# A change to a kernel

A Trainium2 kernel in Tile. Each change is traced through the code before it is run; then its result is given, and at the end why.

## The inputs

From the reference program:

~~~python
D_MODEL = 1024
BATCH = 1
SEQ = 256
DEPTH = 2
N_A_LAYERS = DEPTH // 2
N_B_LAYERS = DEPTH - N_A_LAYERS
EPS = 1e-6
NEG_INF = -1e30
ROPE_THETA = 10000.0
GLA_HEADS = 4
GLA_DK = D_MODEL // (2 * GLA_HEADS)
GLA_DV = D_MODEL // GLA_HEADS
GLA_GATE_RANK = 16
GLA_TAU = 16.0
GLA_CHUNK = 64
GLA_IN = 2 * GLA_HEADS * GLA_DK + 2 * GLA_HEADS * GLA_DV + GLA_GATE_RANK
NSA_HEADS = 16
NSA_KV_HEADS = 4
NSA_GROUP = NSA_HEADS // NSA_KV_HEADS
NSA_HEAD_DIM = D_MODEL // NSA_HEADS
CMP_BLOCK = 32
CMP_STRIDE = 16
CMP_HIDDEN = 4 * NSA_HEAD_DIM
SEL_BLOCK = 64
SEL_TOPK = 16
WINDOW = 512
NSA_QCHUNK = 32
NSA_IN = NSA_HEADS * NSA_HEAD_DIM + 3 * NSA_HEADS
NSA_KV_OUT = 6 * NSA_KV_HEADS * NSA_HEAD_DIM
FORCE_SCORE = 1e4
FFN_DIM = 2816
CONV_WIDTH = 3
gather_blocks = jax.vmap(jax.vmap(lambda blocks, ix: blocks[ix]))
DEPTH_2 = 1
CHUNK = 64
N_META = 16
D_MIX = D_MODEL
M_HEADS = 4
M_HEAD_DIM = (D_MIX // 2) // M_HEADS
M_WIDTH = M_HEADS * M_HEAD_DIM
CONV_W = 4
F_HEADS = 8
def setup_inputs(seed=0):
    out = dict(first_inputs(seed))
    for name, value in second_inputs(seed + 1).items():
        if name != "x":
            out[name + "_2"] = value
    return out
def setup_inputs(seed=0):
    import zlib
    import numpy as np
    out = dict(_drawn_inputs(seed))
    spreads = {}
    factors = {'gla_norm': 3.693,
     'kv_norm': 8.0,
     'cmp_pe_k': 8.0,
     'cmp_pe_v': 6.925,
     'norm_mix_2': 4.118,
     'b_igate_2': 64.0,
     'm_out_norm_2': 21.805,
     'f_q_norm_2': 8.0,
     'f_k_norm_2': 8.0,
     'norm_ffn_2': 22.996}
    for name, (base, spread) in spreads.items():
        noise = np.random.default_rng([zlib.crc32(name.encode()), seed]).standard_normal(out[name].shape)
        drawn = base * np.exp(spread * noise) if base else spread * noise
        out[name] = __import__('jax').numpy.asarray(drawn.astype(out[name].dtype))
    for name, factor in factors.items():
        out[name] = (out[name] * factor).astype(out[name].dtype)
    return out
~~~

## The kernel

This version passes the check below. Parts that the changes do not touch are left out, as marked.

~~~python
from contextlib import ExitStack
import concourse.bass as bass
import concourse.tile as tile
from concourse import mybir
F32 = mybir.dt.float32
F32R = mybir.dt.float32r
BF = mybir.dt.bfloat16
I32 = mybir.dt.int32
U32 = mybir.dt.uint32
AF = mybir.ActivationFunctionType
ALU = mybir.AluOpType
AX = mybir.AxisListType.X
PSUM = bass.MemoryType.PSUM
D = 1024
KT = 8
T = 256
# ... lines 17 to 19 left out
NF = FF // 128
# ... lines 21 to 37 left out
def prep(inp):
# ... lines 39 to 49 left out
    A = {}
    p = np.arange(128)[:, None]
    c = np.arange(128)[None, :]
    P0 = Pack()
# ... lines 54 to 142 left out
class Net:
    RAW, SPL = 4, 4
    TT = ((0, 128), (128, 128))
    TM = ((0, NMETA), (NMETA, 128), (NMETA + 128, 128))
    def __init__(self, tc, A, at, stack):
        self.tc, self.nc, self.A, self.at = tc, tc.nc, A, at
        self.es = stack
        self.k = 0
        self.bg = []
# ... lines 152 to 156 left out
        self.pp = stack.enter_context(tc.tile_pool(name="ps", bufs=8, space=PSUM))
        self.ident = self.t(self.cp, [128, 128])
        self.neg = self.t(self.cp, [128, 8])
        self.nc.gpsimd.memset(self.ident, 0.0)
        self.nc.gpsimd.affine_select(self.ident, self.ident, pattern=[[-1, 128]], compare_op=ALU.not_equal, fill=1.0, base=0,
                                     channel_multiplier=1)
        self.nc.gpsimd.memset(self.neg, -0.5)
    def pool(self, name, stack=None, side=None):
        return (stack or self.es).enter_context(self.tc.tile_pool(name=name, bufs=1, side=side, reuse_waits="tile"))
    def t(self, pool, shape, dt=F32, tag=None, bufs=None):
        self.k += 1
        kw = {}
        if tag:
            kw["tag"] = tag
        if bufs:
            kw["bufs"] = bufs
        return pool.tile(shape, dt, name=f"{tag or 'v'}_{self.k}", **kw)
    def ps(self):
        self.k += 1
        return self.pp.tile([128, 512], F32, name=f"ps_{self.k}", tag="ps")
    def consts(self, name, pool):
        n = self.A[name].shape[1]
        t = self.t(pool, [128, n])
        self.nc.scalar.dma_start(t, self.A[name])
        self.ctiles[name] = t
    def cc(self, what, src="c0"):
        a, b = self.at[src][what]
        return self.ctiles[src][:, a:b]
    def tick(self, n=1):
        for _ in range(n):
            while self.bg:
                try:
                    next(self.bg[0])
                    break
                except StopIteration:
                    self.bg.pop(0)
# ... lines 193 to 195 left out
    def unit(self, ap):
        nc = self.nc
        raw = self.t(self.wp, [128, 1024], F32, tag="raw", bufs=self.RAW)
        nc.sync.dma_start(raw, ap)
        hi = self.t(self.wp, [128, 1024], F32R, tag="whi", bufs=self.SPL)
        nc.scalar.activation(hi, raw, AF.Copy)
        lo = self.t(self.wp, [128, 1024], F32R, tag="wlo", bufs=self.SPL)
        nc.vector.tensor_sub(lo, raw, hi.bitcast(F32))
        return hi, lo
    def split(self, hi, lo, src):
        self.nc.scalar.activation(hi, src, AF.Copy)
        self.nc.vector.tensor_sub(lo, src, hi.bitcast(F32))
    def mm3(self, o, lh, ll, rh, rl, first, last):
        nc = self.nc
        nc.tensor.matmul(o, lh, rh, start=first, stop=False)
        nc.tensor.matmul(o, lh, rl, start=False, stop=False)
        nc.tensor.matmul(o, ll, rh, start=False, stop=last)
    def unit_w(self, ap, xh, xl, n, o):
        hi, lo = self.unit(ap)
        for k in range(KT):
            s = slice(k * 128, (k + 1) * 128)
            self.mm3(o, hi[:, s], lo[:, s], xh[:, k, :n], xl[:, k, :n], k == 0, k == KT - 1)
    def gemm_w(self, units, xh, xl, n, evac, per=1, ticks=1):
# ... lines 219 to 226 left out
    def gemm_t(self, units, xh, xl, tt, evac):
        for g in range(units.shape[0] // 4):
            ps = [self.ps() for _ in tt]
            for u in range(4):
                hi, lo = self.unit(units[4 * g + u])
# ... lines 232 to 241 left out
        self.nc.gpsimd.tensor_scalar(r, v, scale, EPS, op0=ALU.mult, op1=ALU.add)
# ... lines 243 to 249 left out
        nc.vector.tensor_scalar(v, v, scale, EPS, op0=ALU.mult, op1=ALU.add)
# ... lines 251 to 260 left out
        self.rp = self.pool(f"right{self.k}", self.right, "right")
# ... lines 262 to 268 left out
    def xt(self, pool=None, n=T, tag="xt"):
        return [self.t(pool or self.ap, [128, KT, n], F32R, tag=tag + c, bufs=1) for c in "hl"]
    def turn_half(self, xn, hi, lo, k, at):
# ... lines 272 to 274 left out
        src = p.rearrange("p (k t) -> p k t", k=4)
        self.split(hi[:, k:k + 4, at:at + 128], lo[:, k:k + 4, at:at + 128], src)
    class Norm:
# ... lines 278 to 297 left out
        def scale(self, t, i):
# ... lines 299 to 307 left out
        def turn(self, t, g, i=0):
            _, hi, lo = self.dests[i]
# ... lines 310 to 346 left out
    class Residual:
        def __init__(self, net, units, xh, xl):
            self.n, self.units, self.xh, self.xl = net, units, xh, xl
            self.ps = None
            self.done = 0
        def prod(self, ps, t, u, un):
            hi, lo = un
            for j in range(2):
                k, s = 2 * u + j, slice(512 * j, 512 * j + 512)
                a = slice(t * 128, t * 128 + 128)
                self.n.mm3(ps[t], self.xh[:, k, a], self.xl[:, k, a], hi[:, s], lo[:, s], k == 0, k == KT - 1)
        def step(self):
            if not self.ps:
                self.ps = [self.n.ps() for _ in range(2)]
            un = self.n.unit(self.units[self.done])
            for t in range(2):
                self.prod(self.ps, t, self.done, un)
            self.done += 1
        def finish(self, nrm, fill=None):
            n = self.n
            while self.done < 4:
                self.step()
                n.tick()
            for t in range(2):
                n.add_half(nrm, t, 0, self.ps[t])
            ps = [n.ps() for _ in range(2)]
            un = []
            for u in range(4):
                un.append(n.unit(self.units[4 + u]))
                self.prod(ps, 0, u, un[u])
            n.add_half(nrm, 0, 1, ps[0])
            nrm.start(0)
            self.prod(ps, 1, 0, un[0])
            self.prod(ps, 1, 1, un[1])
            nrm.turn(0, 0)
            self.prod(ps, 1, 2, un[2])
            nrm.turn(0, 1)
            self.prod(ps, 1, 3, un[3])
            n.add_half(nrm, 1, 1, ps[1])
            nrm.start(1)
            nrm.turn(1, 0)
            nrm.turn(1, 1)
    def lead(self, units, xh, xl, tt):
        un = [self.unit(units[u]) for u in range(4)]
        ps = [self.ps() for _ in tt]
        def prod(i):
            a = slice(tt[i][0], tt[i][0] + 128)
            for u in range(4):
                for j in range(2):
                    k, s = 2 * u + j, slice(512 * j, 512 * j + 512)
                    self.mm3(ps[i], xh[:, k, a], xl[:, k, a], un[u][0][:, s], un[u][1][:, s], k == 0, k == KT - 1)
        for i in range(len(tt) - 1):
            prod(i)
        def rest():
            prod(len(tt) - 1)
            return ps
        return rest
# ... lines 404 to 411 left out
        self.xh, self.xl = self.xt(n=L2)
# ... lines 413 to 419 left out
    def gla(self):
        nc = self.nc
        with ExitStack() as es:
# ... lines 423 to 428 left out
            xh, xl = self.xh, self.xl
# ... lines 430 to 445 left out
            def decays():
                z = self.t(sp, [128, 4, T])
                mn = self.t(sp, [128, 4, T])
                for h2 in range(2):
                    pz = self.ps()
                    for j in range(2):
# ... lines 452 to 454 left out
                        nc.scalar.activation(z[:, h], zs, AF.Abs, bias=ba[:, h:h + 1])
                        nc.vector.tensor_scalar(mn[:, h], zs, ba[:, h:h + 1], 0.0, op0=ALU.add, op1=ALU.min)
                nc.scalar.activation(z, z, AF.Exp, scale=-1.0)
                nc.scalar.activation(z, z, AF.Ln, bias=1.0)
                nc.vector.tensor_sub(z, mn, z)
                for h in range(4):
                    nc.vector.tensor_tensor_scan(b[:, h], ones, z[:, h], 0.0, op0=ALU.mult, op1=ALU.add)
# ... lines 462 to 465 left out
            def decay(m):
                n = 512 // m
                e = E[m] = self.t(sp, [128, 1024])
                ev, bv = view(e, m), view(bf, m)
                r = bv[:, :, 0, m - 1:m].to_broadcast([128, n, m])
                nc.vector.tensor_sub(ev[:, :, 0], r, bv[:, :, 0])
                nc.vector.tensor_sub(ev[:, :, 1], bv[:, :, 1], r)
                nc.scalar.activation(e, e, AF.Exp, scale=1.0 / 16.0)
            def evac_a(i, p):
                if i == 0:
                    nc.vector.tensor_copy(aT, p[:16, :T])
                    self.bg.append(decays())
                    return
                w, h = divmod(i - 1, 4)
                if w == 0:
                    nc.scalar.activation(qk[:, 0, h], p[:, :T], AF.Copy)
                else:
                    nc.scalar.activation(qk[:, 1, h], p[:, :T], AF.Copy, scale=128.0 ** -0.5)
            self.gemm_w(self.A["gla_a"], xh, xl, T, evac_a)
# ... lines 485 to 490 left out
            oh, ol = self.xt(sp)
            ss = self.t(sp, [128, 8])
            def products(m):
# ... lines 494 to 514 left out
                else:
                    mask = self.cc(f"m{m}", "cg") if m else self.ident
                    for t in range(2):
                        p = self.ps()
                        for h in range(4):
                            s = slice(t * 128, t * 128 + 128)
                            nc.tensor.matmul(p[:, h * 128:(h + 1) * 128], kk[:, h, s], qq[:, h, s], start=True, stop=True)
                        nc.vector.copy_predicated(att[:, t * 4:t * 4 + 4], mask[:, None, :].bitcast(U32).to_broadcast([128, 4, 128]),
                                                  p.rearrange("p (h t) -> p h t", h=4))
            def attention():
# ... lines 525 to 538 left out
                po = {}
                for t in range(2):
                    for h2 in range(2):
                        p = po[t, h2] = self.ps()
                        for j in range(2):
# ... lines 544 to 549 left out
                            nc.scalar.activation(sq, o, AF.Square, accum_out=ss[:, t * 4 + h:t * 4 + h + 1])
                    yield
                r = self.root(sp, ss, 8, 1.0 / 256)
                for t in range(2):
                    for h in range(4):
                        s = slice(h * 256, (h + 1) * 256)
                        nc.vector.scalar_tensor_tensor(on[:, t, s], po[t, h // 2][:, (h % 2) * 256:(h % 2 + 1) * 256], r[:, t * 4 + h:t * 4 + h + 1],
                                                       gg[:, s], op0=ALU.mult, op1=ALU.mult)
                    yield
                for t in range(2):
                    nc.vector.tensor_mul(on[:, t, :512], on[:, t, :512], rg[:, t, :512])
                    self.turn_half(on[:, t, :512], oh, ol, 0, t * 128)
                    yield
            def evac_b(g, ps):
                for t in range(2):
                    s = slice((g % 2) * 512, (g % 2) * 512 + 512)
# ... lines 566 to 569 left out
            self.bg.append(attention())
            self.gemm_t(self.A["gla_b"], xh, xl, self.TT, evac_b)
            self.drain()
            for t in range(2):
                nc.vector.tensor_mul(on[:, t, 512:], on[:, t, 512:], rg[:, t, 512:])
                self.turn_half(on[:, t, 512:], oh, ol, 4, t * 128)
            nrm = self.Norm(self, self.x, [("ffn0", self.xh, self.xl)])
            self.Residual(self, self.A["gla_o"], oh, ol).finish(nrm)
    def ffn(self, l, after, lead):
        nc = self.nc
        with ExitStack() as es:
            sp = self.pool(f"ffn{l}", es)
# ... lines 582 to 584 left out
            def evac(i, p):
                if i == 0:
                    self.close_right()
                    nrm.append(after())
                u = self.t(sp, [128, 2, T], tag="u", bufs=3)
                for j in range(2):
                    w = cw[:, i, j]
                    o, s = u[:, j], p[:, j * T:(j + 1) * T]
                    nc.scalar.activation(o, s, AF.Identity, bias=w[:, 3:4], scale=w[:, 2:3])
                    nc.vector.scalar_tensor_tensor(o[:, 1:], s[:, :T - 1], w[:, 1:2], o[:, 1:], op0=ALU.mult, op1=ALU.add)
                    nc.vector.scalar_tensor_tensor(o[:, 2:], s[:, :T - 2], w[:, 0:1], o[:, 2:], op0=ALU.mult, op1=ALU.add)
# ... lines 596 to 598 left out
                self.split(gh[:, i], gl[:, i], sg)
            nrm = []
            self.gemm_w(self.A[f"up{l}"], self.xh, self.xl, T, evac, per=2)
            nrm = nrm[0]()
            ps = [[self.ps() for _ in range(2)] for _ in range(2)]
            def prod(f, t, g):
                hi, lo = un[f]
                s, w = slice(t * 128, t * 128 + 128), slice(512 * g, 512 * g + 512)
                self.mm3(ps[t][g], gh[:, f, s], gl[:, f, s], hi[:, w], lo[:, w], f == 0, f == NF - 1)
            un = {}
# ... lines 609 to 614 stand in the diff
                self.tick()
            last = range(NF - LAST, NF)
            for f in last:
                un[f] = self.unit(self.A[f"dn{l}"][f])
                prod(f, 0, 0)
            self.add_half(nrm, 0, 0, ps[0][0])
            for f in last:
# ... lines 622 to 624 left out
            for f in last:
# ... lines 626 to 628 left out
            prod(last[0], 1, 1)
            prod(last[1], 1, 1)
            nrm.turn(0, 1)
            prod(last[2], 1, 1)
            prod(last[3], 1, 1)
            self.add_half(nrm, 1, 1, ps[1][1])
            nrm.start(1)
            self.rest = lead()
# ... lines 637 to 659 stand in the diff
            nc.gpsimd.tensor_copy(bid, self.ident)
            xh, xl, kh, kl = self.xh, self.xl, self.kh, self.kl
            kc = self.t(sp, [128, 2, 2, 16])
            vc = self.t(sp, [16, 256])
            vblk = self.t(sp, [128, 8, 2, 64])
            nc.gpsimd.memset(kc, 0.0)
            nc.gpsimd.memset(vc, 0.0)
            kT = self.t(sp, [128, 2, 2, T])
            qT = self.t(sp, [128, 8, T])
            qr = self.t(sp, [128, 8, T])
# ... lines 670 to 676 stand in the diff
                u = self.t(sp, [128, 2, T], tag="rp", bufs=1)
                nc.vector.tensor_mul(u, p.rearrange("p (j t) -> p j t", j=2), cn("sin")[:, None, :].to_broadcast([128, 2, T]))
                nc.gpsimd.tensor_mul(dst, raw, cn("cos")[:, None, :].to_broadcast([128, 2, T]))
                nc.vector.tensor_add(dst, dst, u)
            def rope_later(*a):
                yield
                rope(*a)
                yield
            xs = {}
            def spread(n, raw):
                yield
                xx = xs[n] = [self.t(sp, [128, 520]) for i in range(2)]
                nc.gpsimd.memset(xx[1][:, 512:], 0.0)
                for e in range(2):
                    p = self.ps()
                    nc.tensor.matmul(p, cn(f"dup{e}"), raw.rearrange("p j t -> p (j t)"), start=True, stop=True)
                    src = p.rearrange("p (j b s u) -> p j b s u", j=2, b=16, u=2)
                    for par in range(2):
                        r = slice(64 * par, 64 * par + 64)
                        for i in range(2):
                            nc.vector.tensor_add(xx[i][:, :512].rearrange("p (j e b s) -> p j e b s", j=2, e=2, s=8)[r, :, e],
                                                 src[r, :, :, :, par],
                                                 cn(f"pe{n}")[r, 8 * i:8 * i + 8][:, None, None, :].to_broadcast([64, 2, 16, 8]))
                yield
            def compress(n):
# ... lines 702 to 723 stand in the diff
                    for u in range(2):
                        nc.tensor.matmul(p[:, :64], cn("w2k")[:, u * 128:(u + 1) * 128], gT[:, u], start=u == 0, stop=u == 1)
                    for par in range(2):
                        r = slice(64 * par, 64 * par + 64)
                        nc.vector.tensor_copy(kc[r, :, par, :15], p[r, :64].rearrange("p (j u n) -> p j u n", j=2, u=2)[:, :, par, :15])
                    yield
                    return
                for h in range(4):
                    for u in range(2):
                        nc.tensor.matmul(p[:15, h * 64:(h + 1) * 64], gT[:, u, h * 16:h * 16 + 15], cn("w2v")[:, u * 64:(u + 1) * 64],
                                         start=u == 0, stop=u == 1)
                nc.vector.tensor_copy(vc[:15], p[:15, :256])
                yield
                p = self.ps()
                nc.tensor.matmul(p[:, :256], cn("rep")[:16], vc, start=True, stop=True)
                for j in range(2):
                    nc.vector.tensor_mul(vblk[:, 4 * j:4 * j + 4],
# ... lines 741 to 747 stand in the diff
                self.bg.insert(0, spread("kv"[i], raw) if i < 2 else rope_later(kT[:, i - 2], raw))
                if i < 2:
                    self.bg.append(compress("kv"[i]))
            ps = self.rest()
            for t in range(2):
                nc.scalar.activation(vs[:, t], ps[t], AF.Copy)
            sec = self.nrm.second()
            self.bg.append(sec)
# ... lines 756 to 772 stand in the diff
                for i in range(2):
                    for g in range(2):
                        f = 2 * i + g
                        nc.tensor.matmul(pc[i][32 * f:32 * f + 32, :T], kc[:, j].rearrange("p u n -> p (u n)"), qT[:, 4 * j + f],
                                         start=True, stop=True, tile_position=(0, 32 * f))
                    a = slice(64 * i, 64 * i + 64)
                    nc.scalar.activation(ct[a], pc[i][a, :T], AF.Copy)
                yield
                p = self.ps()
                for t in range(2):
                    nc.tensor.transpose(p[:, t * 128:(t + 1) * 128], ct[:, t * 128:(t + 1) * 128], self.ident)
# ... lines 784 to 787 left out
                mk = lambda n: cn(n).rearrange("p (t n) -> p t n", t=2)[:, :, None].to_broadcast(full)
                mb = m[:, :, None].to_broadcast([128, 16, 16])
# ... lines 790 to 792 left out
                nc.scalar.activation(sc, sc, AF.Exp)
# ... lines 794 to 797 left out
                nc.vector.reciprocal(m, m)
                m3 = m.rearrange("p (t h) -> p t h", t=2)
                nc.vector.tensor_mul(m3, m3, gt[:, :, 8 * j:8 * j + 8])
                nc.vector.tensor_mul(flat, flat, mb)
                yield
                p = self.ps()
                for t in range(2):
# ... lines 805 to 884 stand in the diff
            def query(f):
                i, j = divmod(f, 2)
                if j == 0:
                    qp[i] = self.ps()
                self.unit_w(qu[f], xh, xl, T, qp[i][:, j * T:(j + 1) * T])
                if j:
                    q = qT[:, 2 * i:2 * i + 2]
                    nc.scalar.activation(q.rearrange("p j t -> p (j t)"), qp.pop(i), AF.Copy, scale=0.125)
            def ropes(i):
                rope(qr[:, 2 * i:2 * i + 2], qT[:, 2 * i:2 * i + 2])
            for f in range(4):
                query(f)
# ... lines 897 to 938 stand in the diff
            res.finish(nrm)
    def before_mix2(self):
        nc = self.nc
        self.open_right(["fin", "mix2"])
        meta = self.t(self.rp, [NMETA, D])
        nc.scalar.dma_start(meta, self.A["meta"])
        def make():
            ss = self.t(self.rp, [NMETA, 1])
            sq = self.t(self.rp, [NMETA, D])
            nc.scalar.activation(sq, meta, AF.Square, accum_out=ss)
            r = self.rstd(self.rp, ss, 1, 1.0 / D)
            nc.vector.scalar_tensor_tensor(sq, meta, r, self.gains["mix2"][:NMETA], op0=ALU.mult, op1=ALU.mult)
            p = self.ps()
            for k in range(KT):
                nc.tensor.transpose(p[:, k * NMETA:(k + 1) * NMETA], sq[:, k * 128:(k + 1) * 128], self.ident[:NMETA, :NMETA])
            self.split(self.xh[:, :, :NMETA], self.xl[:, :, :NMETA], p[:, :KT * NMETA].rearrange("p (k t) -> p k t", k=KT))
            return self.Norm2(self, self.x, [("mix2", self.xh, self.xl)], NMETA)
        return make
    def mix2(self):
        nc = self.nc
        cm = lambda n: self.cc(n, "cm")
        with ExitStack() as es:
            sp = self.pool("mix2", es)
            self.consts("cm", sp)
# ... lines 963 to 965 left out
            nc.gpsimd.tensor_copy(bid, self.ident)
# ... lines 967 to 969 left out
            nc.vector.scalar_tensor_tensor(gqk, cm("g_q"), 0.125, cm("g_k"), op0=ALU.mult, op1=ALU.mult)
            xh, xl = self.xh, self.xl
# ... lines 972 to 975 left out
            gT = self.t(sp, [128, 3, 128])
# ... lines 977 to 985 left out
            yh, yl = self.xt(sp)
            E = [self.t(sp, [128, 4, T]) for _ in range(3)]
            STEPS = ((NMETA, 0), (128, 0), (128, 128))
            def gates(p):
                zb = self.t(sp, [128, L2])
                e = self.t(sp, [128, L2])
                nc.scalar.activation(zb, p[:, :L2], AF.Identity, bias=cm("bias"))
                nc.scalar.activation(e, zb, AF.Abs)
                nc.scalar.activation(e, e, AF.Exp, scale=-1.0)
                nc.scalar.activation(e, e, AF.Ln, bias=1.0)
                nc.vector.scalar_tensor_tensor(e, zb, 0.0, e, op0=ALU.min, op1=ALU.subtract)
                nc.vector.tensor_tensor_scan(G, ones, e, 0.0, op0=ALU.mult, op1=ALU.add)
                b0 = self.t(sp, [4, L2])
                nc.vector.tensor_copy(b0, G[32:36])
                nc.vector.tensor_sub(G[0:4], zb[0:4], b0)
                nc.vector.tensor_tensor_scan(b0, ones[0:4], G[0:4], 0.0, op0=ALU.mult, op1=ALU.max)
                nc.vector.tensor_copy(G[96:100], b0)
                self.split(Gh, Gl, G)
                for _ in range(4):
                    yield
                p = self.ps()
                for i, (a, n) in enumerate(TM):
                    nc.tensor.transpose(p[:n, i * 128:(i + 1) * 128], G[:, a:a + n], self.ident)
                nc.vector.tensor_copy(gT[:, 1:], p[:, 128:384].rearrange("p (i c) -> p i c", i=2))
                nc.vector.tensor_copy(gT[:NMETA, 0], p[:NMETA, 0:128])
                yield
                for h2 in range(2):
                    p = self.ps()
                    for j in range(2):
                        h = 2 * h2 + j
                        sl = sel[:, 8 + h:9 + h].to_broadcast([128, 128])
                        o = p[:, j * T:(j + 1) * T]
                        nc.tensor.matmul(o, sl, Gh[:, NMETA:], start=True, stop=False)
                        nc.tensor.matmul(o, sl, Gl[:, NMETA:], start=False, stop=True)
                        for i, (rows, c0) in enumerate(STEPS):
                            nc.vector.tensor_scalar(E[i][:rows, h, c0:], o[:rows, c0:], gT[:rows, i, h:h + 1], 0.0,
                                                    op0=ALU.subtract, op1=ALU.max)
                    yield
            def weights():
                for i, (rows, c0) in enumerate(STEPS):
                    e = E[i][:rows, :, c0:]
                    nc.scalar.activation(e, e, AF.Exp, scale=-1.0)
                    if i:
                        d = E[i][:, :, c0:c0 + 128]
                        nc.gpsimd.tensor_mul(d, d, cm("upper")[:, None, :].to_broadcast([128, 4, 128]))
                yield
                for h in range(4):
# ... lines 1033 to 1037 left out
                    for (rows, c0), e, src in zip(STEPS, E, (pm[:NMETA, :T], p[:, :T], p[:, T:T + 128])):
                        e = e[:rows, h, c0:]
                        nc.vector.scalar_tensor_tensor(e, src, 128.0 ** -0.5, e, op0=ALU.mult, op1=ALU.mult)
                    yield
            cq = cm("cqk").rearrange("p (f j) -> p f j", j=4)
            def evac_w(i, p):
                if i == 0:
                    self.bg.append(gates(p))
# ... lines 1046 to 1050 left out
                nc.scalar.activation(o, s, AF.Copy, scale=w[:, 3:4])
                for j in (2, 1, 0):
                    d = 3 - j
                    nc.vector.scalar_tensor_tensor(o[:, d:], s[:, :L2 - d], w[:, j:j + 1], o[:, d:], op0=ALU.mult, op1=ALU.add)
                nc.scalar.activation(mT[:, i], o, AF.Silu)
            def head_norm(ps, tt, dst, gain):
# ... lines 1057 to 1064 left out
                for i, p in enumerate(ps):
                    f = self.t(sp, [128, 8, 64], tag="fn", bufs=3)
                    nc.vector.tensor_mul(f, p.rearrange("p (h d) -> p h d", h=8),
                                         r[:, 8 * i:8 * i + 8][:, :, None].to_broadcast([128, 8, 64]))
                    fs.append(f)
                yield
                o = 0
                for f, (a, m) in zip(fs, tt):
                    q = self.ps()
                    for j in range(4):
                        nc.tensor.transpose(q[:, j * 128:j * 128 + m], f[:m, 2 * j:2 * j + 2].rearrange("p h d -> p (h d)"),
                                            self.ident[:m, :m])
                    src = q.rearrange("p (j t) -> p j t", j=4)[:, :, :m]
                    if gain is None:
                        nc.scalar.activation(dst[:, :, o:o + m], src, AF.Copy)
                    else:
                        nc.scalar.activation(dst[:, :, o:o + m], src, AF.Copy, scale=gain)
                    o += m
                yield
            mm = lambda o, l, rr, first=False, last=False: nc.tensor.matmul(o, l, rr, start=first, stop=last, skip_group_check=True)
            FP, FT, FO = {}, {}, {}
            def fox(h):
                f, par = divmod(h, 2)
                r = slice(64 * par, 64 * par + 64)
                b = self.ps()
                o1, o0 = b[:, :L2], b[:, L2:L2 + 144]
                mm(o1, fqT[r, f, 128:], fkT[r, f], True)
# ... lines 1092 to 1123 left out
            def fox_v(h):
                f, par = divmod(h, 2)
# ... lines 1126 to 1128 left out
                po = FO[f]
# ... lines 1130 to 1145 left out
            def mlstm():
# ... lines 1147 to 1149 left out
                po = []
# ... lines 1151 to 1201 left out
            bg = self.bg
# ... lines 1203 to 1214 left out
            res = self.Residual(self, self.A["m_o"], yh, yl)
# ... lines 1216 to 1223 left out
    def peer(self, out):
        nc = self.nc
        NB = 16
        x, xh, xl = self.x, self.xh, self.xl
        with ExitStack() as es:
# ... lines 1229 to 1266 left out
            def gates_batch(half, b, op):
# ... lines 1268 to 1275 left out
                for i in range(3):
                    a = self.t(op, full, BF, tag=f"A{i}", bufs=2)
                    (nc.vector if i == 0 else nc.gpsimd).tensor_mul(a, eq, gTs[i][:, None, ts].to_broadcast(full))
                    Ap.append(a)
# ... lines 1280 to 1289 left out
            with ExitStack() as es2:
                kp = self.pool("topk", es2)
                i16 = self.t(kp, [128, 16, 64], BF)
                nc.gpsimd.iota(i16, pattern=[[1, 16], [0, 64]], base=0, channel_multiplier=0, allow_small_or_imprecise_dtypes=True)
                keys = self.t(kp, [128, 16, 128])
                nc.scalar.dma_start(keys.rearrange("p h n -> p (h n)"), self.A["p_k"])
                sco = {}
                val = self.t(kp, [128, 2, 8, 2, 16])
                idx = self.t(kp, [128, 2, 8, 2, 16], U32)
                top = self.t(kp, [128, 2, 8, 16])
                pos = self.t(kp, [128, 2, 8, 16], U32)
                def top16(v, ix, src, n):
                    nc.vector.max(v[:, 0:8], src)
                    nc.vector.max_index(ix[:, 0:8], v[:, 0:8], src)
                    rest = self.t(kp, [128, n], tag=f"rest{n}", bufs=2)
                    nc.vector.match_replace(rest, v[:, 0:8], src, -3.0e38)
                    nc.vector.max(v[:, 8:16], rest)
                    nc.vector.max_index(ix[:, 8:16], v[:, 8:16], rest)
                def tops(h):
# ... lines 1309 to 1314 left out
                    sc = self.t(kp, [128, 2, 2, 128], tag="sco", bufs=2)
# ... lines 1316 to 1321 left out
                    for t in range(2):
                        cand = self.t(kp, [128, 16, 16], tag="cand", bufs=2)
                        nc.vector.tensor_add(cand, val[:, t, h, 0][:, :, None].to_broadcast([128, 16, 16]),
                                             val[:, t, h, 1][:, None, :].to_broadcast([128, 16, 16]))
                        top16(top[:, t, h], pos[:, t, h], cand.rearrange("p a b -> p (a b)"), 256)
                        yield
                def finish():
                    full = [128, 16, 16]
                    t3 = top.rearrange("p t h k -> p (t h) k")
                    sm = self.t(kp, [128, 16])
                    nc.vector.tensor_copy(sm, t3[:, :, 0])
                    nc.vector.tensor_sub(t3, t3, sm[:, :, None].to_broadcast(full))
                    nc.scalar.activation(t3, t3, AF.Exp)
                    nc.vector.tensor_reduce(sm, t3, axis=AX, op=ALU.add)
                    nc.vector.reciprocal(sm, sm)
                    nc.vector.tensor_mul(t3, t3, sm[:, :, None].to_broadcast(full))
                    yield
                    part = []
                    for w in range(2):
                        pi = self.t(kp, [128, 256], I32, tag="pi", bufs=1)
# ... lines 1342 to 1346 left out
                        pb = self.t(kp, [128, 2, 128], BF)
                        nc.vector.tensor_copy(pb.rearrange("p t k -> p (t k)"), pi)
                        part.append(pb)
                    ib = self.t(kp, [128, 2, 8, 2, 16], BF)
                    nc.vector.tensor_copy(ib.rearrange("p t h u k -> p (t h u k)"), idx.rearrange("p t h u k -> p (t h u k)"))
                    yield
                    for w in range(2):
                        ex = self.t(kp, [128, 2, 128], tag="ex", bufs=1)
                        for t in range(2):
                            for hh in range(2):
                                c = slice(64 * hh, 64 * hh + 64)
                                eq = self.t(kp, [128, 16, 64], BF, tag="seq", bufs=1)
                                nc.vector.tensor_tensor(eq, i16, part[w][:, t, c][:, None, :].to_broadcast([128, 16, 64]), op=ALU.is_equal)
                                e4 = eq.rearrange("p a (h k) -> p a h k", h=4)
                                i4 = ib[:, t, 4 * hh:4 * hh + 4, w].rearrange("p h a -> p a h")
                                nc.vector.tensor_mul(e4, e4, i4[:, :, :, None].to_broadcast([128, 16, 4, 16]))
# ... lines 1363 to 1368 left out
                        for t in range(2):
                            nc.tensor.transpose(p[:, t * 128:(t + 1) * 128], ex[:, t], self.ident)
                        nc.vector.tensor_copy((iT, jT)[w], p[:, :T])
                    p = self.ps()
                    for t in range(2):
                        nc.tensor.transpose(p[:, t * 128:(t + 1) * 128], top[:, t].rearrange("p h k -> p (h k)"), self.ident)
                    rest = self.t(kp, [128, T], tag="ex", bufs=1)
# ... lines 1376 to 1383 left out
                for h in range(8):
                    for p2 in range(2):
                        p = self.ps()
                        self.unit_w(self.A["p_q"][2 * h + p2], xh, xl, T, p[:, :T])
                        q = qT[h, p2] = self.t(kp, [128, T], tag="qT", bufs=4)
                        nc.scalar.activation(q, p[:, :T], AF.Copy)
                        self.tick()
                    if h == 7:
                        self.close_right()
                    self.bg.append(tops(h))
# ... lines 1394 to 1396 left out
                self.bg.append(finish())
# ... lines 1398 to 1400 left out
            hb = self.pool("peerh2", es)
            op = self.pool("onehot", es)
            def phase(fs, half=None):
                n = len(fs)
                bb = list(range(T // NB)) if half is not None else []
                for i, f in enumerate(fs):
                    f()
                    while bb and len(bb) > (T // NB) * (n - 3 - i) / (n - 2):
                        gates_batch(half, bb.pop(0), op)
# ... lines 1410 to 1413 left out
            H.pop(0)
# ... lines 1415 to 1417 left out
            last = {}
            for i, (t, g) in enumerate(((0, 0), (0, 1), (1, 0), (1, 1))):
                for c in range(128 - VL, 128):
                    if i == 0:
                        last[c] = v_load(c)
                    v_prod(c, *last[c], t, g)
                o = x[:, t, g * 512:(g + 1) * 512]
                nc.vector.tensor_add(o, ys[t, g], o)
                nc.sync.dma_start(out[t * 128:(t + 1) * 128, g * 512:(g + 1) * 512], o)
def tile_network(tc, A, at, out):
    with ExitStack() as es:
# ... lines 1429 to 1436 stand in the diff
def kernel(**inputs):
    import numpy as np
    import concourse.bacc as bacc
    from concourse.bass_utils import run_bass_kernel_spmd
    arrays, at = prep(inputs)
    nc = bacc.Bacc("TRN2", target_bir_lowering=False, num_devices=1)
    arrays = {"in_" + k: np.ascontiguousarray(v) for k, v in arrays.items()}
    A = {k[3:]: nc.dram_tensor(k, v.shape, mybir.dt.from_np(v.dtype), kind="ExternalInput").ap() for k, v in arrays.items()}
# ... lines 1445 to 1449 left out
~~~

## The check

Each version is built for the chip and then run in the instruction-level simulator with its race detector on. The run must end, and the outputs must be finite and agree with the reference within bounds. A version can fail by a data race, a semaphore race, a deadlock, NaN or inf, wrong values, a read of memory that it has not written, or a refusal by the build. The simulator fills memory that was never written with NaN and refuses most reads of bytes that still belong to an earlier tile. Tile gives a tile its slot at its first write; tiles of one tag take their slots in the order in which the code first writes them, while other ready work may be reordered; a deadlock over slots is found when the kernel is built.

## Change 1, to the kernel above

~~~diff
--- before.py
+++ after.py
@@ -609,6 +609,8 @@
             LAST = 4
             for f in range(NF - LAST):
                 un[f] = self.unit(self.A[f"dn{l}"][f])
+                if l == 0 and f % 2:
+                    self.load_w1(f // 2)
                 for t in range(2):
                     for g in range(2):
                         prod(f, t, g)
@@ -637,23 +639,23 @@
             nrm.turn(1, 0)
             nrm.turn(1, 1)
             self.nrm = nrm
+    def load_w1(self, i):
+        if i < 8:
+            n, i = "kv"[i // 4], i % 4
+            w = self.w1[n, i] = self.t(self.rp, [128, 4, 256])
+            self.nc.sync.dma_start(w, self.A[f"cw1{n}"][:, 4 * i:4 * i + 4])
     def before_nsa(self):
         self.open_right(["kv", "mix1"])
+        self.consts("cn", self.kp)
         self.kh, self.kl = self.xt(self.rp, tag="kt")
+        self.w1 = {}
         return lambda: self.Norm(self, self.x, [("kv", self.kh, self.kl), ("mix1", self.xh, self.xl)])
     def nsa(self):
         nc = self.nc
         cn = lambda n: self.cc(n, "cn")
         with ExitStack() as es:
             sp = self.pool("nsa", es)
-            self.consts("cn", sp)
-            w1 = []
-            def load_w1(n, i):
-                w = self.t(sp, [128, 4, 256], tag="w1", bufs=4)
-                nc.sync.dma_start(w, self.A[f"cw1{n}"][:, 4 * i:4 * i + 4])
-                w1.append(w)
-            for i in range(4):
-                load_w1("k", i)
+            w1 = self.w1
             bcm = self.t(sp, [128, 128], BF)
             bid = self.t(sp, [128, 128], BF)
             nc.gpsimd.tensor_copy(bcm, cn("causal"))
@@ -670,7 +672,7 @@
             vs = self.t(sp, [128, 2, 512])
             gt = self.t(sp, [128, 2, 48])
             pcT = self.t(sp, [128, 2, T])
-            oh, ol = self.xt(sp)
+            mm = lambda o, l, rr, first=False, last=False: nc.tensor.matmul(o, l, rr, start=first, stop=last, skip_group_check=True)
             def rope(dst, raw):
                 p = self.ps()
                 nc.tensor.matmul(p, cn("rot"), raw.rearrange("p j t -> p (j t)"), start=True, stop=True)
@@ -702,22 +704,13 @@
                 xx = xs[n]
                 ph = self.ps()
                 for jj in range(16):
-                    i = jj // 8
-                    nc.tensor.matmul(ph[:64, :256], xx[i].rearrange("p (n s) -> p n s", s=8)[:, i:i + 64, jj % 8], w1[0][:, jj % 4],
-                                     start=jj == 0, stop=jj == 15)
+                    src = xx[jj // 8].rearrange("p (n s) -> p n s", s=8)[:, jj // 8:jj // 8 + 64, jj % 8]
+                    for u in range(2):
+                        mm(ph[:, u * 64:(u + 1) * 64], w1[n, jj // 4][:, jj % 4, u * 128:(u + 1) * 128], src, jj == u == 0, jj == 15)
                     if jj % 4 == 3:
-                        w1.pop(0)
-                        if n == "k":
-                            load_w1("v", jj // 4)
                         yield
-                ge = self.t(sp, [64, 256], tag="ge", bufs=1)
-                nc.scalar.activation(ge, ph[:64, :256], AF.Gelu_apprx_tanh)
-                yield
-                p = self.ps()
-                for u in range(2):
-                    nc.tensor.transpose(p[:, u * 64:u * 64 + 64], ge[:, u * 128:(u + 1) * 128], self.ident[:64, :64])
                 gT = self.t(sp, [128, 2, 64], tag="geT", bufs=1)
-                nc.vector.tensor_copy(gT.rearrange("p u n -> p (u n)"), p[:, :128])
+                nc.scalar.activation(gT.rearrange("p u n -> p (u n)"), ph[:, :128], AF.Gelu_apprx_tanh)
                 yield
                 p = self.ps()
                 if n == "k":
@@ -741,7 +734,6 @@
                                          p[:, j * 128:(j + 1) * 128].rearrange("p (u d) -> p u d", u=2)[:, None].to_broadcast([128, 4, 2, 64]),
                                          cn("blk").rearrange("p (g u) -> p g u", u=2)[:, :, :, None].to_broadcast([128, 4, 2, 64]))
                 yield
-            later = []
             def evac_kv(i, p):
                 raw = self.t(sp, [128, 2, T], tag="kraw", bufs=2)
                 nc.scalar.activation(raw.rearrange("p j t -> p (j t)"), p, AF.Copy)
@@ -756,17 +748,20 @@
             self.gemm_w(self.A["kv_a"], kh, kl, T, evac_kv, per=2, ticks=2)
             for _ in sec:
                 pass
-            hi, lo = self.unit(self.A["nsa_q"][0])
             p = self.ps()
-            for t in range(2):
-                a = slice(t * 128, t * 128 + 128)
-                for k in range(KT):
-                    s = slice(k * 128, k * 128 + 48)
-                    self.mm3(p[:, t * 48:(t + 1) * 48], xh[:, k, a], xl[:, k, a], hi[:, s], lo[:, s], k == 0, k == KT - 1)
-            gf = gt.rearrange("p t c -> p (t c)")
-            nc.scalar.activation(gf, p[:, :96], AF.Exp, scale=-1.0)
-            nc.vector.tensor_scalar(gf, gf, 1.0, None, op0=ALU.add)
-            nc.vector.reciprocal(gf, gf)
+            self.unit_w(self.A["nsa_q"][0], xh, xl, T, p[:, :T])
+            def gates(p):
+                e = self.t(sp, [48, T])
+                nc.scalar.activation(e, p[:48, :T], AF.Exp, scale=-1.0)
+                yield
+                p = self.ps()
+                for t in range(2):
+                    nc.tensor.transpose(p[:, t * 48:(t + 1) * 48], e[:, t * 128:(t + 1) * 128], self.ident[:48, :48])
+                gf = gt.rearrange("p t c -> p (t c)")
+                nc.vector.tensor_scalar(gf, p[:, :96], 1.0, None, op0=ALU.add)
+                nc.vector.reciprocal(gf, gf)
+                yield
+            self.bg.append(gates(p))
             def comp(j):
                 pc = [self.ps() for _ in range(2)]
                 ct = self.t(sp, [128, T], tag="ct", bufs=1)
@@ -805,80 +800,90 @@
                     nc.tensor.transpose(p[:, t * 128:(t + 1) * 128], sc[:, t].rearrange("p h n -> p (h n)"), self.ident)
                 nc.scalar.activation(pcT[:, j], p[:, :T], AF.Copy)
                 yield
-            S, PT, PO = {}, {}, {}
+            S, SC, PT, PO, P0 = {}, {}, {}, {}, {}
             def scores(h):
                 f, par = divmod(h, 2)
                 j = f // 4
                 r = slice(64 * par, 64 * par + 64)
                 b1, b0 = self.ps(), self.ps()
-                mm = lambda o, l, rr, first=False, last=False: nc.tensor.matmul(o, l, rr, start=first, stop=last, skip_group_check=True)
                 for br in range(2):
                     mm(b1[:, br * 256:(br + 1) * 256], qr[r, f, 128:], kT[r, br, j], br == 0)
                 mm(b1.rearrange("p (u k) -> p u k", u=2)[:, :, 128:], bid, bcm[:, None, :].to_broadcast([128, 2, 128]), last=True)
                 for br in range(2):
                     mm(b0[:, br * 128:(br + 1) * 128], qr[r, f, :128], kT[r, br, j, :128], br == 0)
                 mm(b0[:, :256], bid, bcm[:, None, :].to_broadcast([128, 2, 128]), last=True)
-                m = self.t(sp, [128, 2, 2], tag="sm", bufs=3)
-                s = self.t(sp, [128, 2, 2], tag="ssum", bufs=3)
+                m = self.t(s2, [128, 2, 2], tag="sm", bufs=3)
+                if par == 0:
+                    SC[f] = self.t(s2, [128, 2, 2, 2], tag="ssum", bufs=3)
+                s = SC[f]
                 pr = {}
                 for t, b, n in ((1, b1, 256), (0, b0, 128)):
                     bv = b[:, :2 * n].rearrange("p (u k) -> p u k", u=2)
                     nc.vector.tensor_reduce(m[:, t], bv, axis=AX, op=ALU.max)
                     nc.vector.tensor_scalar(m[:, t], m[:, t], -1.0, None, op0=ALU.mult)
-                    q = pr[t] = self.t(sp, [128, 2, n], tag=f"p{t}", bufs=2)
+                    q = pr[t] = self.t(s2, [128, 2, n], tag=f"p{t}", bufs=3)
                     for br in range(2):
-                        nc.scalar.activation(q[:, br], bv[:, br], AF.Exp, bias=m[:, t, br:br + 1], accum_out=s[:, t, br:br + 1])
-                nc.vector.reciprocal(s, s)
-                nc.vector.tensor_mul(s, s, gt[:, :, 16:48].rearrange("p t (b h) -> p t b h", b=2)[:, :, :, h])
-                for t in (1, 0):
-                    for br in range(2):
-                        nc.vector.tensor_scalar(pr[t][:, br], pr[t][:, br], s[:, t, br:br + 1], None, op0=ALU.mult)
+                        nc.scalar.activation(q[:, br], bv[:, br], AF.Exp, bias=m[:, t, br:br + 1], accum_out=s[:, t, br, par:par + 1])
                 S[h] = pr
+                if par:
+                    nc.vector.reciprocal(s, s)
+                    nc.vector.tensor_mul(s, s, gt[:, :, 16:48].rearrange("p t (b f h) -> p t b f h", b=2, h=2)[:, :, :, f])
             def turned(h):
+                f, par = divmod(h, 2)
                 pr = S.pop(h)
-                p1, p0 = self.ps(), self.ps()
+                p1 = self.ps()
                 for c in range(2):
                     for br in range(2):
                         nc.tensor.transpose(p1[:, (2 * c + br) * 128:(2 * c + br + 1) * 128], pr[1][:, br, c * 128:(c + 1) * 128], self.ident)
+                if par == 0:
+                    P0[f] = self.ps()
+                p0 = P0[f]
                 for br in range(2):
-                    nc.tensor.transpose(p0[:, br * 128:(br + 1) * 128], pr[0][:, br], self.ident)
-                t1 = self.t(sp, [128, 2, 2, 128], tag="pt1", bufs=2)
-                t0 = self.t(sp, [128, 2, 128], tag="pt0", bufs=2)
+                    nc.tensor.transpose(p0[:, (2 * par + br) * 128:(2 * par + br + 1) * 128], pr[0][:, br], self.ident)
+                t1 = PT[h] = self.t(s2, [128, 2, 2, 128], tag="pt1", bufs=3)
                 nc.scalar.activation(t1.rearrange("p c u k -> p (c u k)"), p1, AF.Copy)
-                nc.vector.tensor_copy(t0.rearrange("p u k -> p (u k)"), p0[:, :256])
-                PT[h] = t1, t0
-            def values(h):
-                f, par = divmod(h, 2)
+                if par:
+                    t0 = PT[f, 0] = self.t(s2, [128, 2, 2, 128], tag="pt0", bufs=2)
+                    nc.vector.tensor_copy(t0.rearrange("p h u k -> p (h u k)"), p0)
+            def values(f):
                 j = f // 4
-                t1, t0 = PT.pop(h)
-                mm = lambda o, l, rr, first=False, last=False: nc.tensor.matmul(o, l, rr, start=first, stop=last, skip_group_check=True)
-                if par == 0:
-                    PO[f] = self.ps()
-                po = PO[f]
-                r = slice(64 * par, 64 * par + 64)
-                hk = 2 * j + par
-                for br in range(2):
-                    c = slice(br * 256 + hk * 64, br * 256 + hk * 64 + 64)
-                    mm(po[r, 128:T], vs[:, 0, c], t1[:, 0, br], br == 0)
-                    mm(po[r, :128], vs[:, 0, c], t0[:, br])
-                    mm(po[r, 128:T], vs[:, 1, c], t1[:, 1, br])
-                if par == 1:
-                    mm(po[:, :T], vblk[:, f].rearrange("p u d -> p (u d)"), pcT[:, j], last=True)
-                    self.split(oh[:, f], ol[:, f], PO.pop(f)[:, :T])
-            def heads(a, b):
-                for h in range(a, b):
-                    scores(h)
-                    yield
-                    if h >= 2:
-                        values(h - 2)
-                    if h >= 1:
-                        turned(h - 1)
-                    yield
-                if b == 16:
-                    values(14)
-                    turned(15)
-                    yield
-                    values(15)
+                po = self.ps().rearrange("p (t u h d) -> p t u h d", t=2, u=2, h=2)
+                t0 = PT.pop((f, 0))
+                for par in range(2):
+                    t1 = PT.pop(2 * f + par)
+                    hk = 2 * j + par
+                    for br in range(2):
+                        c = slice(br * 256 + hk * 64, br * 256 + hk * 64 + 64)
+                        mm(po[:, 1, br, par], t1[:, 0, br], vs[:, 0, c], par == br == 0)
+                        mm(po[:, 1, br, par], t1[:, 1, br], vs[:, 1, c])
+                        mm(po[:, 0, br, par], t0[:, par, br], vs[:, 0, c], last=True)
+                u = self.t(s2, [128, 2, 2, 2, 64], tag="ou", bufs=2)
+                fl = lambda a: a.rearrange("p t u h d -> p (t u h) d")
+                nc.vector.tensor_mul(fl(u), fl(po), SC.pop(f).rearrange("p t u h -> p (t u h)")[:, :, None].to_broadcast([128, 8, 64]))
+                o = PO[f] = self.t(s2, [128, 2, 128], tag="os", bufs=2)
+                nc.gpsimd.tensor_add(o.rearrange("p t (h d) -> p t h d", h=2), u[:, :, 0], u[:, :, 1])
+            def outs(f):
+                o = PO.pop(f)
+                p = self.ps()[:, :T]
+                mm(p, vblk[:, f].rearrange("p u d -> p (u d)"), pcT[:, f // 4], True)
+                for t in range(2):
+                    mm(p[:, t * 128:(t + 1) * 128], o[:, t], self.ident, last=True)
+                self.split(oh[:, f], ol[:, f], p)
+            def heads():
+                LA = 1
+                for h in range(16 + 2 * LA + 3):
+                    if h < 16:
+                        scores(h)
+                        yield
+                    i = h - LA
+                    if 0 <= i < 16:
+                        turned(i)
+                    i = h - LA - 2
+                    if 0 <= i < 16 and i % 2 == 0:
+                        values(i // 2)
+                    i = h - LA - 4
+                    if 0 <= i < 16 and i % 2 == 0:
+                        outs(i // 2)
                     yield
             qu = self.A["nsa_q"][1:]
             qp = {}
@@ -897,42 +902,42 @@
                 self.tick()
                 if f == 2:
                     ropes(0)
-            res = self.Residual(self, self.A["nsa_o"], oh, ol)
             self.drain()
             self.close_right()
             self.open_right(["ffn1"])
-            hg = heads(0, 16)
+            s2 = self.pool("nsa2", es)
+            oh, ol = self.xt(s2)
+            res = self.Residual(self, self.A["nsa_o"], oh, ol)
             c0, c1 = comp(0), comp(1)
-            step = lambda g: next(g, None)
+            self.bg += [c0, c1]
+            hg = heads()
+            step = lambda: next(hg, None)
             query(4)
             ropes(1)
-            step(c0)
-            step(hg)
+            self.tick()
+            step()
+            step()
             query(5)
-            step(c0)
-            step(hg)
-            step(hg)
+            self.tick()
+            step()
+            step()
+            self.tick()
             query(6)
             ropes(2)
-            step(c0)
-            step(hg)
+            self.tick()
+            step()
+            step()
             query(7)
-            step(c0)
-            step(c1)
-            step(hg)
-            step(hg)
+            self.tick()
+            step()
+            step()
             ropes(3)
-            step(c1)
-            for i in range(3):
-                step(hg)
-                step(hg)
-                if i < 2:
-                    step(c1)
-            for h in range(6, 16):
-                step(hg)
-                if h in (8, 11, 14):
+            for h in range(4, 16):
+                self.tick()
+                step()
+                step()
+                if h in (8, 12, 15):
                     res.step()
-                step(hg)
             for _ in hg:
                 pass
             nrm = self.Norm(self, self.x, [("ffn1", self.xh, self.xl)])
@@ -1429,8 +1434,10 @@
         n = Net(tc, A, at, es)
         n.begin()
         n.gla()
-        n.ffn(0, n.before_nsa, lambda: n.lead(A["kv_b"], n.kh, n.kl, n.TT))
-        n.nsa()
+        with ExitStack() as es2:
+            n.kp = n.pool("nsac", es2)
+            n.ffn(0, n.before_nsa, lambda: n.lead(A["kv_b"], n.kh, n.kl, n.TT))
+            n.nsa()
         n.ffn(1, n.before_mix2, lambda: n.lead(A["m_t"], n.xh, n.xl, n.TM))
         n.mix2()
         n.peer(out)
~~~

### Trace

**1. The hunks, in order.**
- `ffn`: for l == 0 and odd f, `load_w1(f // 2)`, a sync-queue DMA.
- `load_w1`/`before_nsa`: eight untagged [128,4,256] tiles in `self.rp`; "cn" constants move to `self.kp`.
- `nsa` head: the four-slot "w1" ring goes; `oh, ol` leave `sp`; `mm` is defined early.
- `compress`: hidden layer computed transposed; "ge" and its transposes go.
- Gates: `unit_w` plus generator `gates(p)` in `bg`.
- `scores`/`turned`/`values`/`outs`/`heads`: scaling moves after the value product; tags sm, ssum, p0/p1, pt1, pt0, ou, os in `s2`; `P0[f]` spans two heads.
- Driver: `bg += [c0, c1]`, new ticks, `res.step` at 8, 12, 15.
- `tile_network`: `kp` wraps ffn 0 and nsa.

**2. Are all w1 tiles loaded, under the right names, before use?** In `range(NF - LAST)`, with NF = 2816/128 = 22, f runs 0..17. Odd f gives i = 0 (f=1), 4 (f=9), 7 (f=15), and 8 (f=17), stopped by `if i < 8`. In `n, i = "kv"[i // 4], i % 4` the right side is evaluated first, so i=7 gives ("v",3) and columns 12:16. `self.w1 = {}` and the new `rp` are made by `after()` in the up-gemm's evac i == 0, before the down loop. `compress` reads `w1[n, jj // 4]`, keys 0..3. `rp` closes after `self.drain()`, which finishes every `compress`. Closed.

**3. The constants.** `consts` sets `ctiles["cn"]` from `before_nsa`; the first reader is `cn("causal")` in nsa. `kp` closes after nsa. It is opened on the left before "ffn0" and receives its tile later, while "ffn0" stands above it. Whether the allocator takes that is the builder's affair; the Trainium skill does not say.

**4. `compress` flags.** `jj == u == 0` is true only for jj=0,u=0. That matmul clears the whole bank's bits (the Trainium skill's PSUM page: the full 2 KiB bank on the written quadrants). At jj=0,u=1 columns 64:128 have clear bits and are overwritten; jj=1..15 add to both. lhsT is [128,128], src [128,64], output [128,64]. For jj=8, `src` is rows 1:65 of 65 with s=0, within 520. The result is hidden × n, what the old transposes gave. Gelu reads columns 0:128, all written. Closed.

**5. Gates.** `unit_w` uses all 128 columns of each k slice; rows 0:48 are the former 48 gate columns. The other rows are not read. `e` is [48,256]; each transpose writes [128,48] at t*48; then 1+e and reciprocal. Same `gt`. `gates` runs before `comp` and `heads` because `drain` precedes both. Its PSUM tile is held through the first queries, along with one `qp`, and `compress`'s `ph`: well under 8.

**6. Normalising sums.** `s` is [t, br, par], each par writing its column by `accum_out`. At par=1 all eight are present before `reciprocal`. The gate view `(b f h)` with h=2 indexes b*16 + 2f + par, the old b*16 + h. Both are [128,2,2,2]. In `values`, `fl(po)` orders t,u,h; `SC.pop(f)` flattens t,u,h alike. Closed.

**7. `values` flags and blocks.** `par == br == 0` is true once, at par=0,br=0, block (1,0,0). The bank's bits are cleared there; the other seven 64-column blocks start by overwrite; only the t=1 blocks take a second product, which adds. All 8×64 = 512 columns are written. Query half 1 uses key chunks 0 and 1, half 0 chunk 0 from `t0[:, par, br]`, matching columns (2*par+br)*128 in `turned`. Output is query × d. `outs` starts with vblk over 256 columns, then adds `o[:, t]` transposed through the identity; rows (h d) match (u d). The t=1 blocks never get stop; `skip_group_check=True` covers the group check, and the PSUM page says last_mm has no effect. `tensor_mul` has one PSUM input; the GpSimd add is all SBUF. Closed.

**8. Rings, LA=1.** Iteration h does scores(h), turned(h-1), values at even h-3, outs at even h-5.
- pt1, 3 slots: at h=5, turned(4) writes before values(1) reads 2 and 3; live are 2,3,4, and the slot of 1 was released by values(0) at h=3. Exactly fits.
- pt0, 2: written at 2f+2, read at 2f+3.
- ssum, 3: f from 2f to 2f+3; two live.
- os, 2: values(f+1) at 2f+5 comes before outs(f) there; two live.
- p0/p1, 3: two live.
- PSUM: `P0` 1, residual 2, plus short-lived pairs; no more than about 6.
The last trips: turned(15) at 16, values(7) at 17, outs(7) at 19, within range(21).

**9. Do ticks start c1 before query(7)?** `comp(1)` reads qT[:,4..7]; qT 6 and 7 are written only by query(7). `tick` pops a finished generator and goes straight on to the next. Ticks before query(7): after query 4, after query 5, one more, after query 6: four. With three yields in `comp`, the fourth tick would start c1 and read unwritten qT. Printed yields are three, but lines 784-787, 790-792 and 794-797 are left out. The old driver gave c0 exactly four steps and c1 exactly four, which fits four yields. On that count tick 4 finishes c0's work and tick 5, after query(7), starts c1. This is not closed by a printed line; it stays a real risk.

**10. Producers in time.** Eight steps before the loop complete iterations 0..3, so loop h is iteration h. pcT[:,0] is first read at iteration 5 (c0 done); pcT[:,1] at outs(4), iteration 13; c1 takes ticks 5..8, done by h=7. ropes(1) precedes iteration 4, ropes(2) iteration 8, ropes(3) iteration 12. `res.step` at 8 needs oh 0,1 (iterations 5,7); at 12 needs 2,3 (9,11); at 15 needs 4,5 (13,15, both steps run first). Closed.

**11. Space.** ffn 0 gains 32 KiB of w1 and the constants; nsa itself shrinks before `close_right`, and `s2` comes after. The visible part in ffn 0 (mainly gh/gl 44, u 6, wp 48, xh/xl 17, x 8, right 56 KiB) leaves tens of KiB, with unseen tiles. The total cannot be formed.

**12. Names.** `later` has no printed reader; `s2` is bound before `heads` first runs; no printed line of `Net` uses `kp`.

**13. Weighing.** No certain fault is found. The riskiest new access is c1's read of qT 6 and 7, held back by the fourth tick falling within c0, as the old four-step schedule indicates; SBUF space in ffn 0 comes second. The forecast is a pass.

Verdict before the run: it passes the check (chance of passing: 77 in 100).

### Result

The version passed the check.

## Why change 1 passed

A near version read memory that it had not written, or went out of bounds:

~~~text
RuntimeError: Attempt to read data for sbuf tensor xth_629_4011 (id: 524) accessed memory that's potentially conflicting with
  - v_80_492 (line 173, 
~~~

From that version to this one:

~~~diff
--- before.py
+++ after.py
@@ -735,5 +735,4 @@
                                          cn("blk").rearrange("p (g u) -> p g u", u=2)[:, :, :, None].to_broadcast([128, 4, 2, 64]))
                 yield
-            later = []
             def evac_kv(i, p):
                 raw = self.t(sp, [128, 2, T], tag="kraw", bufs=2)
@@ -937,7 +936,7 @@
                 self.tick()
                 step()
-                if h in (9, 12, 15):
+                step()
+                if h in (8, 12, 15):
                     res.step()
-                step()
             for _ in hg:
                 pass
~~~

Program order decides this case: a `Residual` step must come after the `outs` calls that fill its slices. `res.step()` number n, counted from 0, reads `xh[:, k, a]` for k = 2n and 2n+1, so the third reads `oh[:, 4]` and `oh[:, 5]`. `outs(f)` writes `oh[:, f]` in the second half of iteration 2f+5, so `outs(5)` is in iteration 15, after the `yield` that follows `scores(15)`. Eight steps run before the loop, so loop h drives iteration h.

In this version both `step()` calls precede `if h in (8, 12, 15)`, so `outs(5)` has been issued. The calls at 8 and 12 need slices filled by iterations 7 and 11.

The near version put `res.step()` between the two steps. Its calls at 9 and 12 were covered, but at 15 the matmuls read slice 5 before `outs(5)` was issued. The message names `xth_629_4011`, which matches the "xth" tag of `oh`, and an earlier tile `v_80_492` on the same bytes. The exact slice is inferred from the code. The rule against such a read comes from the check and the message. Dependencies follow the traced order, so no wait could supply a write that was traced later.

On a chip. No chip run of this version is shown, and a pass in the simulator leaves that open.

The trace in hindsight. Step 10 decided it: "at 15 needs 4,5 (13,15, both steps run first)" is the ordering whose absence broke the near version. Step 13 instead ranked c1's read of qT 6 and 7 first.

Step 12 is false: "no printed line of `Net` uses `kp`"; `before_nsa` has `self.consts("cn", self.kp)`, and `tile_network` sets `n.kp` before calling it.

Step 9 rested on left-out yields in `comp`. The pass settles that c1 read no unwritten `qT`, consistent with the four yields inferred. Steps 3 and 11 left pool placement and space open; the build accepted both.

To carry over. When a generator-driven pipeline is interleaved with a consumer, find which half of which iteration writes the last slice each consumer call reads, and check that this `next` precedes the call, the last call above all.
